# A change to a kernel

A Trainium2 kernel in Tile. Each change is traced through the code before it is run; then its result is given, and at the end why.

## The inputs

From the reference program:

~~~python
D_MODEL = 1024
BATCH = 1
SEQ = 256
DEPTH = 1
N_META = 16
GRID_W = 64
DN_HEADS = 4
DN_HEAD_DIM = 128
DN_WIDTH = DN_HEADS * DN_HEAD_DIM
DN_CHUNK = 64
CONV_W = 5
AT_Q_HEADS = 8
AT_KV_HEADS = 2
AT_HEAD_DIM = 64
AT_WIDTH = AT_Q_HEADS * AT_HEAD_DIM
AT_KV_WIDTH = AT_KV_HEADS * AT_HEAD_DIM
Q_BLOCK = 128
ROPE_THETA = 10000.0
ROPE_AXIS_DIM = AT_HEAD_DIM // 2
D_FF = 4 * D_MODEL
EPS = 1e-6
MIX_WIDTH = DN_WIDTH + AT_WIDTH
IN_SIZES = (DN_WIDTH, DN_WIDTH, DN_WIDTH, DN_WIDTH, 2 * DN_HEADS, 2 * DN_HEADS, AT_WIDTH, AT_KV_WIDTH, AT_KV_WIDTH)
IN_COLS = 4 * DN_WIDTH + 4 * DN_HEADS + AT_WIDTH + 2 * AT_KV_WIDTH
DEPTH_2 = 2
N_A_LAYERS = max(1, DEPTH_2 // 2)
N_B_LAYERS = DEPTH_2 - N_A_LAYERS
A_HEADS = D_MODEL // 128
A_HEAD_DIM = 64
A_V_DIM = 2 * A_HEAD_DIM
A_QK_WIDTH = A_HEADS * 2 * A_HEAD_DIM
A_V_WIDTH = A_HEADS * A_V_DIM
LAMBDA_INIT_BASE = 0.8
LAMBDA_INIT_AMP = 0.6
LAMBDA_INIT_RATE = 0.3
ROPE_THETA_2 = 500000.0
ROT_DIM = A_HEAD_DIM // 4
def setup_inputs(seed=0):
    out = dict(first_inputs(seed))
    for name, value in second_inputs(seed + 1).items():
        if name != "x":
            out[name + "_2"] = value
    return out
def setup_inputs(seed=0):
    import zlib
    import numpy as np
    out = dict(_drawn_inputs(seed))
    spreads = {}
    factors = {'dn_out_norm': 2.982,
     'q_norm': 8.0,
     'k_norm': 8.0,
     'norm_mix_post': 3.178,
     'norm_mlp_pre': 3.674,
     'norm_mlp_post': 3.456,
     'a_lambda_q2_2': 8.0,
     'a_lambda_k2_2': 8.0,
     'a_subln_g_2': 4.716,
     'kv_norm_g_2': 5.83,
     'mix_pre_g_2': 3.784,
     'mix_post_g_2': 3.576,
     'ffn_pre_g_2': 3.168,
     'ffn_post_g_2': 4.707,
     'a_lambda_q1_2': 64.0,
     'a_lambda_k1_2': 8.0}
    for name, (base, spread) in spreads.items():
        noise = np.random.default_rng([zlib.crc32(name.encode()), seed]).standard_normal(out[name].shape)
        drawn = base * np.exp(spread * noise) if base else spread * noise
        out[name] = __import__('jax').numpy.asarray(drawn.astype(out[name].dtype))
    for name, factor in factors.items():
        out[name] = (out[name] * factor).astype(out[name].dtype)
    return out
~~~

## The kernel

This version passes the check below. Parts that the changes do not touch are left out, as marked.

~~~python
from contextlib import ExitStack, contextmanager
import numpy as np
import concourse.bass as bass
import concourse.tile as tile
from concourse import mybir
F32 = mybir.dt.float32
F32R = mybir.dt.float32r
BF16 = mybir.dt.bfloat16
AF = mybir.ActivationFunctionType
ALU = mybir.AluOpType
AX = mybir.AxisListType
PSUM = bass.MemoryType.PSUM
NOSYNC = mybir.DependencyInfo(mybir.DependencyClass.NoSync, mybir.DependencyReason.DATA)
LNEXP, SILU = "natural_log_exp_and_others", "silu_and_others"
P = 128
NM = 16
NR = 256
NT = NM + NR
KT = 8
DH = 4
NEG = -1.0e30
EPS = 1e-6
LEVELS = (1, 2, 4, 8, 16, 32, 64)
UNIT = 1024
def _pack(c):
    off, at = {}, 0
    for k, v in c.items():
        off[k] = (at, v.shape[1])
        at += v.shape[1]
    return np.ascontiguousarray(np.concatenate([np.asarray(v) for v in c.values()], 1)), off
def _constants():
# ... lines 32 to 36 left out
    mix = {
# ... lines 38 to 40 left out
        "off": 1.0 - eye, "pick": np.tile(np.arange(7) == 3, (P, 1)) * 1.0,
# ... lines 42 to 48 left out
    rows, cols = np.divmod(np.arange(NR), 64)
# ... lines 50 to 71 left out
    return packs
def _stationary(w, rows=None, cols=None):
    w = np.asarray(w)
    if rows is not None:
        w = w[rows]
    if cols is not None:
        w = w[:, cols]
    k, m = w.shape
    t = w.reshape(k // P, P, m // P, P).transpose(1, 2, 0, 3).reshape(P, -1, UNIT)
    return np.ascontiguousarray(t.transpose(1, 0, 2))
def _moving(w):
    w = np.asarray(w)
    k, m = w.shape
    t = w.reshape(k // P, P, m // 512, 512).transpose(1, 2, 0, 3).reshape(P, -1, UNIT)
    return np.ascontiguousarray(t.transpose(1, 0, 2))
_GAINS = ["norm_mix_pre", "norm_mix_post", "norm_mlp_pre", "norm_mlp_post", "mix_pre_0", "mix_post_0",
          "ffn_pre_0", "ffn_post_0", "kv_norm", "mix_pre_1", "mix_post_1", "ffn_pre_1", "ffn_post_1"]
def _vectors(I):
# ... lines 90 to 96 left out
    c["qn"] = np.tile(I["q_norm"][0], 2)[:, None]
    c["kn"] = np.tile(I["k_norm"][0], 2)[:, None]
    c["dno"] = I["dn_out_norm"][0][:, None]
    c["sub"] = I["a_subln_g_2"][0][:, None]
    c["alog"] = np.broadcast_to(I["a_log"][0].reshape(1, 8), (P, 8))
    c["dtb"] = np.broadcast_to(I["dt_bias"][0].reshape(1, 8), (P, 8))
    for n, k in (("lq", "q"), ("lk", "k")):
        v = np.stack([I[f"a_lambda_{k}1_2"][0], I[f"a_lambda_{k}2_2"][0]], 1)
        c[n] = np.concatenate([v, np.zeros_like(v)], 0)
    return _pack(c)
def _prepare(I):
    I = {k: np.asarray(v) for k, v in I.items()}
    packs = _constants()
    packs["vecs"] = _vectors(I)
    h = np.concatenate([I["meta_tokens"], I["x"][0]], 0)
    w_in = I["w_in"][0]
    dn, at0 = np.arange(512), 2048 + 16
    pair = np.concatenate([np.concatenate([np.arange(64) + 64 * j, np.arange(64) + 64 * (4 + j)]) for j in range(4)])
    cols = np.concatenate([512 + dn, dn, 1024 + dn, at0 + 512 + np.arange(256), at0 + pair, 1536 + dn])
    qkv, kv, bq = I["a_w_qkv_2"][0], I["kv_w_2"], I["b_w_q_2"][0]
    inter = lambda n, w: np.concatenate([np.concatenate([np.arange(P) + P * j, w + np.arange(P) + P * j]) for j in range(n)])
    A = {
        "hT": np.ascontiguousarray(h.T.reshape(KT, P, NT).transpose(1, 0, 2)),
        "w_ba": np.ascontiguousarray(w_in[:, 2048:2064].reshape(KT, P, 16).transpose(1, 0, 2).reshape(P, 128)),
        "w_in": _stationary(w_in, cols=cols),
        "w_out_a": _stationary(I["w_out"][0], rows=512 + pair), "w_out_d": _stationary(I["w_out"][0], rows=dn),
        "w_up": _stationary(I["w_up"][0]), "w_down": _stationary(I["w_down"][0]),
        "w_qk": _stationary(qkv, cols=inter(KT, 1024)), "w_v": _moving(qkv[:, 2048:]),
        "w_o": _stationary(I["a_w_o_2"][0]),
        "kv_v": _moving(kv[:, 1024:]),
        "kq": _stationary(np.concatenate([kv[:, :1024], bq], 1), cols=inter(KT, 1024)),
        "b_o": _stationary(I["b_w_o_2"][0]),
    }
    for l in (0, 1):
        A[f"gu{l}"] = _stationary(I["ffn_w_gate_up_2"][l], cols=inter(22, 2816))
        A[f"fd{l}"] = _stationary(I["ffn_w_down_2"][l])
    A.update({n: p for n, (p, _) in packs.items()})
    return A, {n: o for n, (_, o) in packs.items()}
class _Feed:
    def __init__(self, b, names):
        self.b = b
        self.todo = [(n, u) for n in names for u in range(b.I[n].shape[0])]
        self.loaded, self.parts = [], None
        self.at = UNIT
        self.count = 0
    def load(self):
        b = self.b
        if self.todo:
            name, u = self.todo.pop(0)
            raw = b.wraw.tile([P, UNIT], F32, tag="raw", name="raw")
            b.nc.sync.dma_start(raw, b.I[name][u])
            self.loaded.append(raw)
    def take(self, n):
        b = self.b
        if self.at == UNIT:
            self.load()
            raw = self.loaded.pop(0)
            hi = b.wsp.tile([P, UNIT], F32R, tag="whi", name="whi")
            lo = b.wsp.tile([P, UNIT], F32R, tag="wlo", name="wlo")
            b.nc.scalar.copy(hi, raw)
            self.count += 1
            eng = b.nc.gpsimd if b.share and self.count % b.share == 0 else b.nc.vector
            eng.tensor_sub(lo, raw, hi.bitcast(F32))
            self.parts = (hi, lo)
            self.at = 0
        at = self.at
        self.at += n
        return tuple(t[:, at:at + n] for t in self.parts)
class _Net:
    def __init__(self, ctx, tc, I, off, names):
        self.tc, self.nc, self.I, self.off = tc, tc.nc, I, off
        pool = lambda n, bufs, **k: ctx.enter_context(tc.tile_pool(name=n, bufs=bufs, **k))
        self.cp = pool("cp", 1)
        self.wraw = pool("wraw", 4)
        self.wsp = pool("wsp", 3)
        self.pacc = pool("pacc", 2, space=PSUM)
        self.x = self.cp.tile([P, KT, NT], F32, name="x")
        self.share = 0
        self.tabs = {}
        self.since = []
        self.hold = None
        self.load(self.cp, "vecs")
        self.feed = _Feed(self, names)
        for j in range(0, KT, 2):
            self.nc.sync.dma_start(self.x[:, j:j + 2], I["hT"][:, j:j + 2])
            if j < 4:
                self.feed.load()
        self.load(self.cp, "c_base")
        self.table(LNEXP)
    def load(self, pool, name):
        t = pool.tile([P, self.I[name].shape[1]], F32, name=name)
        self.nc.sync.dma_start(t, self.I[name])
        for k, (a, w) in self.off[name].items():
            self.tabs[k] = t[:, a:a + w]
    def c(self, n):
        return self.tabs[n]
    def v(self, n, j=0):
        return self.tabs[n][:, j:j + 1]
    @contextmanager
    def stage(self, name, bufs, banks, alias={}):
        tc = self.tc
        with tc.tile_pool(name=name, bufs=1) as sb, tc.tile_pool(name=name + "_ps", bufs=1, space=PSUM) as ps:
            self.sb, self.ps, self.bufs, self.banks, self.alias = sb, ps, bufs, banks, alias
            yield sb
    def t(self, tag, n=NR, dt=F32):
        tag = self.alias.get(tag, tag)
        w, bufs = self.bufs[tag]
        return self.sb.tile([P, w], dt, tag=tag, name=tag, bufs=bufs)[:, :n]
    def pt(self, tag, n=512):
        return self.ps.tile([P, 512], F32, tag=tag, name=tag, bufs=self.banks[tag])[:, :n]
    def one(self, n, name):
        return self.sb.tile([P, n], F32, name=name)
    def acc(self):
        return self.pacc.tile([P, 512], F32, tag="acc", name="acc")
    def pair(self, n=NR, tag="pair"):
        t = self.t(tag, 2 * n, F32R)
        return t[:, :n], t[:, n:]
    def table(self, name):
        ins = self.nc.scalar.preload_act_table_set(name)
        for i in self.since:
            self.tc.add_manual_dep(ins.ins, i.ins.name, NOSYNC, reason="table set")
        self.since, self.loaded = [], ins
    def act(self, out, src, fn, **k):
        with self.tc.issue_after(self.loaded.ins):
            self.since.append(self.nc.scalar.activation(out, src, fn, **k))
    def mm(self, out, l, r, start=True, stop=True):
        return self.nc.tensor.matmul(out, l, r, start=start, stop=stop)
    def mm3(self, out, w, a, start, stop):
        (wh, wl), (ah, al) = w, a
        i = self.mm(out, wh, ah, start, False)
        if start and self.hold is not None:
            self.tc.add_manual_dep(i.ins, self.hold.ins.name, NOSYNC, reason="kept for later")
        self.mm(out, wh, al, False, False)
        self.mm(out, wl, ah, False, stop)
    def project(self, feed, acts, n):
        out = self.acc()[:, :n]
        for k, a in enumerate(acts):
            self.mm3(out, feed.take(P), a, k == 0, k == len(acts) - 1)
        return out
    def split(self, hi, lo, src):
        self.nc.scalar.copy(hi, src)
        self.nc.vector.tensor_sub(lo, src, hi.bitcast(F32))
    def transpose(self, out, src):
        n = src.shape[0]
        self.nc.tensor.transpose(out, src, self.c("ident")[:n, :n])
    def rsqrt(self, ss, n, d, out=None, tags=("ln", "y0", "vv")):
        V, S = self.nc.vector, self.nc.scalar
        parts = ss.shape[0]
        ln, y, v = (self.t(t, n)[:parts] for t in tags)
        r = ln if out is None else out
        self.act(ln, ss, AF.Ln, bias=self.c("eps")[:parts], scale=1.0 / d)
        S.activation(v, ss, AF.Identity, bias=self.c("eps")[:parts], scale=1.0 / d)
        self.act(y, ln, AF.Exp, scale=-0.5)
        S.activation(ln, y, AF.Square)
        V.scalar_tensor_tensor(ln, ln, -0.5, v, ALU.mult, ALU.mult)
        V.scalar_tensor_tensor(r, ln, 1.5, y, ALU.add, ALU.mult)
        return r
    def total(self, sq, n, w="ones", tag=None):
        ps = self.pt(tag or ("tot" if "tot" in self.banks else "dn"), n)
        self.mm(ps, self.c(w), sq)
        return ps
    def squares(self, ss, j, src, n):
        if j == 0:
            self.nc.scalar.activation(ss, src, AF.Square)
        else:
            sq = self.t("sq", n)
            self.nc.scalar.activation(sq, src, AF.Square)
            self.nc.vector.tensor_add(ss, ss, sq)
    def norm_in(self, gains, tok):
        nc = self.nc
        n = tok.stop - tok.start
        outs = [[self.pair(n) for _ in range(KT)] for _ in gains]
        ss = self.t("ss", n)
        for j in range(KT):
            xj = self.x[:, j, tok]
            for g, o in zip(gains, outs):
                hi, lo = o[j]
                nc.scalar.activation(hi, xj, AF.Copy, scale=self.v(g, j))
                nc.vector.scalar_tensor_tensor(lo, xj, self.v(g, j), hi.bitcast(F32), ALU.mult, ALU.subtract)
            self.squares(ss, j, xj, n)
        r = self.cp.tile([P, NT], F32, tag="r", name="r", bufs=1)[:, :n]
        self.rsqrt(self.total(ss, n), n, 1024, out=r)
        return outs, r
    def residual(self, feed, acts, gain, scale=None, part=None):
        nc = self.nc
        tok = slice(NM, NT)
        ms = [self.t("m", 2 * NR) for _ in range(KT // 2)]
        m = [ms[j // 2][:, j % 2 * NR:(j % 2 + 1) * NR] for j in range(KT)]
        ss = self.t("ss", NR)
        for j in range(KT):
            ps = self.project(feed, acts, NR)
            if part is not None:
                nc.vector.tensor_add(m[j], ps, part[j])
            elif scale is not None:
                nc.vector.tensor_mul(m[j], ps, scale)
            else:
                nc.scalar.copy(m[j], ps)
            self.squares(ss, j, m[j], NR)
        r = self.rsqrt(self.total(ss, NR), NR, 1024)
        for j in range(KT):
            t = self.t("mr")
            nc.vector.scalar_tensor_tensor(t, m[j], self.v(gain, j), r, ALU.mult, ALU.mult)
            nc.vector.tensor_add(self.x[:, j, tok], self.x[:, j, tok], t)
    NORM = {"ss": (NT, 1), "sq": (NT, 2), "ln": (NT, 2), "y0": (NT, 2), "vv": (NT, 2),
            "m": (512, 4), "mr": (NR, 2)}
    def mix(self, feed):
        bufs = dict(self.NORM, pair=(2 * NT, 8), apair=(512, 4), cs=(NT, 4), cy=(NT, 2), dn=(512, 26), sx=(512, 10), mt=(P, 6),
                    az=(NT, 3), ash=(NT, 1), aq=(NT, 2), pr=(NT, 3), pts=(3 * P, 2), mx=(1, 4), sm=(1, 4))
        del bufs["m"]
        with self.stage("mix", bufs, {"dn": 2, "sc": 1, "as": 1, "apt": 1, "apo": 1}, {"m": "dn", "prm": "pair"}) as sb:
            self.load(sb, "c_mix")
            self.share = 2
            self._mix(feed, sb)
            self.share = 0
    def _mix(self, feed, sb):
        nc = self.nc
        V, S, G = nc.vector, nc.scalar, nc.gpsimd
        tiles = ((0, NM), (NM, P), (NM + P, P))
        dn = lambda: self.t("dn", 512)
        (a,), r = self.norm_in(["norm_mix_pre"], slice(0, NT))
        areal = [(h[:, NM:], l[:, NM:]) for h, l in a]
        wba = self.one(P, "wba")
        nc.sync.dma_start(wba, self.I["w_ba"])
        wbh = sb.tile([P, P], F32R, name="wbh")
        wbl = sb.tile([P, P], F32R, name="wbl")
        self.split(wbh, wbl, wba)
        lv = {}
        for s in LEVELS:
            lv[s] = sb.tile([P, 2, P], BF16, name=f"lev{s}")
        src = [dn() for _ in range(4)]
        for q in range(4):
            w = min(512, 256 * len(LEVELS) - 512 * q)
            nc.sync.dma_start(src[q][:, :w], self.I["c_lev"][:, 512 * q:512 * q + w])
            for e in range(w // 256):
                G.tensor_copy(lv[LEVELS[2 * q + e]].rearrange("p d f -> p (d f)"), src[q][:, 256 * e:256 * (e + 1)])
        pads = []
        for q in range(2):
# ... lines 334 to 337 left out
        def conv_tile(n, cj, out):
            ps = self.project(feed, a, NT)
            pad = pads[n % 2]
            V.tensor_mul(pad[:, 2:NT + 2], ps, r)
            y = self.t("cy", NT)
            w = lambda q: self.v("conv", cj * 5 + q)
            V.tensor_scalar(y, pad[:, 0:NT], w(0), None, ALU.mult)
            for q in range(1, 5):
                V.scalar_tensor_tensor(y, pad[:, q:q + NT], w(q), y, ALU.mult, ALU.add)
            self.act(out, y, AF.Silu)
            return out
        self.table(SILU)
        kT = sb.tile([P, DH, NT], F32, name="kT")
        qT = sb.tile([P, DH, NT], F32, name="qT")
# ... lines 352 to 355 left out
        vs = [conv_tile(j, 8 + j, self.t("cs", NT)) for j in range(DH)]
# ... lines 357 to 380 left out
        self.act(e, t0, AF.Exp, scale=-1.0)
# ... lines 382 to 391 left out
        pt = psg[:, 32:56].rearrange("p (t f) -> p t f", t=3)
# ... lines 393 to 406 left out
        def norms(srcs, n, d):
            ps = self.pt("dn")[:DH, :n]
            for h in range(DH):
                self.mm(ps, self.c("pick")[:, 3 - h:7 - h], srcs[h], h == 0, h == DH - 1)
            return self.rsqrt(ps, n, d)
        def spread(rs, h, n):
            ps = self.pt("dn", n)
            self.mm(ps, self.c("ident")[:DH, h:h + 1].to_broadcast([DH, P]), rs)
            return ps
        for src, c in ((kT, 1.0), (qT, float(P) ** -0.5)):
# ... lines 417 to 426 left out
        H = [slice(h * P, (h + 1) * P) for h in range(DH)]
        def natural(src, t):
            o, n = tiles[t]
            ps = self.pt("dn")
            for h in range(DH):
                self.transpose(ps[:n, H[h]], src(h)[:, o:o + n])
            d = dn()
            S.copy(d[:n], ps[:n])
            return d
        QE, PT, LT, T, U, X, size = {}, {}, {}, {}, {}, {}, {}
        kk, qk = {}, {}
# ... lines 438 to 448 left out
            V.tensor_mul(v8(kk), v8(ps), row(self.c("off")[:n, :n], n, n, 8))
# ... lines 450 to 467 left out
                V.tensor_mul(h4(kk[t]), h4(ps), row(self.c("off"), P, P))
# ... lines 469 to 522 left out
        sx = lambda: self.t("sx", 512)
# ... lines 524 to 536 left out
        def scan(pairs, tag, last):
            R = {}
# ... lines 539 to 570 left out
        KD = {}
# ... lines 572 to 577 left out
        vn = [natural(lambda h: vs[h], t) for t in range(3)]
# ... lines 579 to 593 left out
        self.table(SILU)
        sz = []
        for j in range(DH):
            ps = self.project(feed, areal, NR)
            z = self.t("cs", NR)
            V.tensor_mul(z, ps, r[:, NM:])
            self.act(z, z, AF.Silu)
            sz.append(z)
        self.table(LNEXP)
        part = []
        for j in range(KT):
            if j % 2 == 0:
                pm = self.t("prm", 512)
            part.append(pm[:, j % 2 * NR:(j % 2 + 1) * NR])
            S.copy(part[j], self.project(feed, axial, NR))
        self.hold = None
        o4 = lambda tl, t: tl[:, :, t * P:(t + 1) * P]
        od = qT[:, :, :NR]
        sq = [dn()[:, :NR] for h in range(DH)]
        for d, t in second:
            ps = self.pt("dn")
# ... lines 615 to 618 left out
        for h in range(DH):
            S.activation(sq[h], od[:, h], AF.Square)
        rs = norms(sq, NR, P)
        delta = []
        for h in range(DH):
            V.scalar_tensor_tensor(sz[h], sz[h], self.c("dno"), od[:, h], ALU.mult, ALU.mult)
            V.tensor_mul(od[:, h], sz[h], spread(rs, h, NR))
            delta.append(self.pair(tag="dn"))
            self.split(*delta[-1], od[:, h])
        self.residual(feed, delta, "norm_mix_post", part=part)
    def axial(self, feed, a, areal, r, tiles):
        nc = self.nc
        V, S, G = nc.vector, nc.scalar, nc.gpsimd
        swap = [(p + 16) % 32 for p in range(32)]
        def heads(n, gain, tok, keep):
            acts, rr = (a, r) if n == NT else (areal, r[:, NM:])
            z = self.t("az", n)
            V.tensor_mul(z, self.project(feed, acts, n), rr)
            sq = self.t("sq", n)
            S.activation(sq, z, AF.Square)
            rs = self.rsqrt(self.total(sq, n, "bones", "as"), n, 64)
            V.scalar_tensor_tensor(z, z, self.c(gain), rs, ALU.mult, ALU.mult)
            sh = self.t("ash", n)
            V.stream_shuffle(sh, z, swap)
            V.tensor_mul(keep, z, self.c("cosa")[:, tok])
            G.tensor_mul(sh, sh, self.c("sina")[:, tok])
            V.tensor_add(keep, keep, sh)
            return keep
        ak = heads(NT, "kn", slice(0, NT), self.one(NT, "ak"))
        avz = self.t("az", NT)
        V.tensor_mul(avz, self.project(feed, a, NT), r)
        av = self.one(3 * P, "avn")
        ps = self.pt("apt")
        for t, (o, n) in enumerate(tiles):
            self.transpose(ps[:n, t * P:(t + 1) * P], avz[:, o:o + n])
        S.copy(av[:NM, 0:P], ps[:NM, 0:P])
        S.copy(av[:, P:3 * P], ps[:, P:3 * P])
        out = []
        for j in range(4):
            aq = heads(NR, "qn", slice(NM, NT), self.t("aq"))
            po = self.pt("apo")
            for kv in range(2):
                hp = slice(kv * 64, kv * 64 + 64)
                for qt in range(2):
                    o = po[hp, qt * P:(qt + 1) * P]
                    ps = self.pt("as", NT)
                    self.mm(ps, aq[hp, qt * P:(qt + 1) * P], ak[hp])
                    mx, sm = self.t("mx", 1), self.t("sm", 1)
                    V.tensor_reduce(mx, ps, AX.X, ALU.max)
                    V.tensor_scalar(mx, mx, -0.125, None, ALU.mult)
                    pr = self.t("pr", NT)
                    self.act(pr, ps, AF.Exp, bias=mx, scale=0.125, accum_out=sm)
                    V.reciprocal(sm, sm)
                    V.tensor_scalar(pr, pr, sm, None, ALU.mult)
                    pt = self.pt("apt")
                    self.transpose(pt[:, :P], pr[:, NM:NM + P])
                    self.transpose(pt[:, P:2 * P], pr[:, NM + P:])
                    self.transpose(pt[:NM, 2 * P:3 * P], pr[:, :NM])
                    sa = self.t("pts", 3 * P)
                    S.copy(sa[:, :2 * P], pt[:, :2 * P])
                    V.tensor_copy(sa[:NM, 2 * P:], pt[:NM, 2 * P:3 * P])
                    self.mm(o, av[:, P + kv * 64:P + kv * 64 + 64], sa[:, :P], True, False)
                    self.mm(o, av[:, 2 * P + kv * 64:2 * P + kv * 64 + 64], sa[:, P:2 * P], False, False)
                    self.mm(o, av[:NM, kv * 64:kv * 64 + 64], sa[:NM, 2 * P:], False, True)
            z = self.t("az")
            S.copy(z, po[:, :NR])
            out.append(self.pair(tag="apair"))
            self.split(*out[-1], z)
        return out
    def mlp(self, feed):
        nc = self.nc
        with self.stage("mlp", dict(self.NORM, pair=(512, 40), h=(NR, 2)), {"tot": 2}):
            (a,), r = self.norm_in(["norm_mlp_pre"], slice(NM, NT))
            r2 = self.one(NR, "r2")
            nc.vector.tensor_mul(r2, r, r)
            hid = []
            for j in range(32):
                ps = self.project(feed, a, NR)
                h = self.t("h")
                nc.scalar.activation(h, ps, AF.Relu)
                nc.vector.tensor_mul(h, h, h)
                hid.append(self.pair())
                self.split(*hid[-1], h)
            self.residual(feed, hid, "norm_mlp_post", r2)
    def swiglu(self, feed, l):
        nc = self.nc
        with self.stage(f"ffn{l}", dict(self.NORM, pair=(512, 30), h=(NR, 2), gt=(NR, 2)), {"tot": 2}):
            (a,), r = self.norm_in([f"ffn_pre_{l}"], slice(NM, NT))
            self.table(SILU)
            hid = []
            for j in range(22):
                pg = self.project(feed, a, NR)
                t = self.t("gt")
                nc.vector.tensor_mul(t, pg, r)
                self.act(t, t, AF.Silu)
                pu = self.project(feed, a, NR)
                h = self.t("h")
                nc.vector.tensor_mul(h, pu, t)
                hid.append(self.pair())
                self.split(*hid[-1], h)
            self.table(LNEXP)
            self.residual(feed, hid, f"ffn_post_{l}", r)
    def values(self, feed, a, r):
        nc = self.nc
        psr = self.pt("tot")
        for t in range(2):
            self.mm(psr[:, t:t + 1], r[0:1, t * P:(t + 1) * P], self.c("ones")[0:1, 0:1])
        rc = self.one(2, "rcol")
        nc.vector.tensor_copy(rc, psr[:, 0:2])
        out = [[self.t("vn", 512) for cb in range(2)] for t in range(2)]
        for cb in range(2):
            ps = [self.acc(), self.acc()]
            for k in range(KT):
                wh, wl = feed.take(512)
                for t in range(2):
                    ah, al = (p[:, t * P:(t + 1) * P] for p in a[k])
                    self.mm(ps[t], ah, wh, k == 0, False)
                    self.mm(ps[t], al, wh, False, False)
                    self.mm(ps[t], ah, wl, False, k == KT - 1)
            for t in range(2):
                nc.scalar.activation(out[t][cb], ps[t], AF.Copy, scale=rc[:, t:t + 1])
        return out
    def diff(self, feed):
        bufs = dict(self.NORM, pair=(512, 8), hp=(512, 8), vn=(512, 4), qk=(NR, 6), dsh=(NR, 2), dp=(3 * P, 6),
                    dat=(3 * P, 2), of=(NR, 2), dmx=(4, 4), dsm=(4, 4))
        with self.stage("diff", bufs, {"ds": 3, "dpt": 1, "do": 1, "tot": 1}) as sb:
            self.load(sb, "c_diff")
            self._diff(feed, sb)
    def _diff(self, feed, sb):
        nc = self.nc
        V, S, G = nc.vector, nc.scalar, nc.gpsimd
        (a,), r = self.norm_in(["mix_pre_0"], slice(NM, NT))
        idb = self.idb = self.cp.tile([P, P], BF16, name="idb")
        ngb = sb.tile([P, P], BF16, name="ngb")
        V.tensor_copy(idb, self.c("ident"))
        V.tensor_copy(ngb, self.c("negb"))
        lam, nlam, g8 = self.one(2, "lam"), self.one(1, "nlam"), self.one(1, "g8")
        V.tensor_mul(lam, self.c("lq"), self.c("lk"))
        ps = self.pt("tot", 2)
        self.mm(ps, self.c("ones"), lam)
        self.act(lam, ps, AF.Exp)
        V.tensor_sub(nlam, lam[:, 1:2], lam[:, 0:1])
        V.tensor_scalar(nlam, nlam, -0.2, None, ALU.add)
        V.tensor_scalar(g8, self.c("sub"), 0.8, None, ALU.mult)
        cr, sr = self.one(NR, "cr"), self.one(NR, "sr")
        V.tensor_mul(cr, self.c("cosd"), r)
        V.tensor_mul(sr, self.c("sind"), r)
        swap = [p ^ 8 if p < 16 else p for p in range(32)]
        def rot():
            ps = self.project(feed, a, NR)
            o, sh = self.t("qk"), self.t("dsh")
            V.tensor_mul(o, ps, cr)
            V.stream_shuffle(sh, ps, swap)
            G.tensor_mul(sh, sh, sr)
            G.tensor_add(o, o, sh)
            return o
        v = self.values(feed, a, r)
        hl = []
        for j in range(KT):
            q, k = rot(), rot()
            pt = self.pt("dpt")
            sc = [self.pt("ds") for _ in range(2)]
            mx, sm = self.t("dmx", 4), self.t("dsm", 4)
            pr = [self.t("dp", 3 * P) for _ in range(2)]
            for e in range(2):
                hp = slice(e * 64, e * 64 + 64)
                for qt in range(2):
                    o, n, i = qt * P, P * (qt + 1), 2 * qt + e
                    s = sc[e][:, o:o + n]
                    self.mm(s, q[hp, o:o + P], k[hp, :n], True, False)
                    self.mm(s[:, n - P:], idb, ngb, False, True)
                    V.tensor_reduce(mx[:, i:i + 1], s, AX.X, ALU.max)
            V.tensor_scalar(mx, mx, -0.125, None, ALU.mult)
            for e in range(2):
                for qt in range(2):
                    o, n, i = qt * P, P * (qt + 1), 2 * qt + e
                    self.act(pr[e][:, o:o + n], sc[e][:, o:o + n], AF.Exp, bias=mx[:, i:i + 1], scale=0.125,
                             accum_out=sm[:, i:i + 1])
            V.reciprocal(sm, sm)
# ... lines 798 to 810 left out
            self.mm(po[:, P:], v[1][cb][:, o:o + P], at[:, 2 * P:], False, True)
            of, sq = self.t("of"), self.t("sq")
            V.tensor_copy(of, po)
            S.activation(sq, of, AF.Square)
            rs = self.rsqrt(self.total(sq, NR), NR, P)
            V.scalar_tensor_tensor(of, of, g8, rs, ALU.mult, ALU.mult)
            hl.append(self.pair(tag="hp"))
            self.split(*hl[-1], of)
        self.residual(feed, hl, "mix_post_0")
    def stick(self, feed):
        bufs = dict(self.NORM, pair=(512, 16), hp=(512, 8), vn=(512, 4), qk=(NR, 6), zz=(3 * P, 3), sl=(3 * P, 3),
                    sp=(3 * P, 3), sat=(3 * P, 3), of=(NR, 2))
        with self.stage("stick", bufs, {"sz": 2, "sc": 2, "so": 1, "tot": 1}) as sb:
            self.load(sb, "c_stick")
            self._stick(feed, sb)
    def _stick(self, feed, sb):
        nc = self.nc
        V, S, G = nc.vector, nc.scalar, nc.gpsimd
        (ak, aq), r = self.norm_in(["kv_norm", "mix_pre_1"], slice(NM, NT))
        ngs = sb.tile([P, P], BF16, name="ngs")
        V.tensor_copy(ngs, self.c("negs"))
        v = self.values(feed, ak, r)
        hl = []
        for j in range(KT):
            k, q = self.t("qk"), self.t("qk")
            V.tensor_mul(k, self.project(feed, ak, NR), r)
            V.scalar_tensor_tensor(q, self.project(feed, aq, NR), 0.125, r, ALU.mult, ALU.mult)
            po = self.pt("so")
            for e in range(2):
                hp = slice(e * 64, e * 64 + 64)
                zt = self.pt("sz", 3 * P)
                self.mm(zt[:, :NR], k[hp, :P], q[hp])
                self.mm(zt[:, NR:], k[hp, P:], q[hp, P:])
                z, L, sp = self.t("zz", 3 * P), self.t("sl", 3 * P), self.t("sp", 3 * P)
                S.copy(z, zt)
                S.activation(L, z, AF.Abs)
                self.act(L, L, AF.Exp, scale=-1.0)
                self.act(L, L, AF.Ln, bias=self.c("one"))
                V.scalar_tensor_tensor(sp, z, 0.0, L, ALU.max, ALU.add)
                for o in (0, 2 * P):
                    G.tensor_mul(sp[:, o:o + P], sp[:, o:o + P], self.c("strict"))
                ct = self.pt("sc", 3 * P)
                self.mm(ct[:, :NR], self.c("ntrib"), sp[:, :NR], True, False)
                self.mm(ct[:, P:NR], self.c("nones"), sp[:, NR:], False, False)
                self.mm(ct[:, :P], self.idb, ngs, False, True)
                self.mm(ct[:, NR:], self.c("ntrib"), sp[:, NR:], True, False)
                self.mm(ct[:, NR:], self.idb, ngs, False, True)
                at = self.t("sat", 3 * P)
                V.tensor_add(at, z, ct)
                self.act(at, at, AF.Exp)
                cb, o = divmod((2 * j + e) * 64, 512)
                self.mm(po[hp, :NR], v[0][cb][:, o:o + 64], at[:, :NR], True, False)
                self.mm(po[hp, P:NR], v[1][cb][:, o:o + 64], at[:, NR:], False, True)
            of = self.t("of")
            V.tensor_copy(of, po[:, :NR])
            hl.append(self.pair(tag="hp"))
            self.split(*hl[-1], of)
        self.residual(feed, hl, "mix_post_1")
_ORDER = ["w_in", "w_out_a", "w_out_d", "w_up", "w_down", "w_v", "w_qk", "w_o", "gu0", "fd0", "kv_v", "kq", "b_o", "gu1", "fd1"]
def program(tc, I, out, off):
    with ExitStack() as ctx:
        b = _Net(ctx, tc, I, off, _ORDER)
        feed = b.feed
        b.mix(feed)
        b.mlp(feed)
        b.diff(feed)
        b.swiglu(feed, 0)
        b.stick(feed)
        b.swiglu(feed, 1)
        b.nc.sync.dma_start(out, b.x[:, :, NM:])
def kernel(**inputs):
    import concourse.bacc as bacc
    from concourse.bass_utils import run_bass_kernel_spmd
    arrays, off = _prepare(inputs)
    nc = bacc.Bacc("TRN2", target_bir_lowering=False, num_devices=1)
    aps = {n: nc.dram_tensor(n, a.shape, mybir.dt.from_np(a.dtype), kind="ExternalInput").ap() for n, a in arrays.items()}
    out = nc.dram_tensor("out", (P, KT, NR), F32, kind="ExternalOutput").ap()
    with tile.TileContext(nc) as tc:
        program(tc, aps, out, off)
    r = run_bass_kernel_spmd(nc, [arrays], core_ids=[0])
    return np.ascontiguousarray(r.results[0]["out"].transpose(2, 1, 0).reshape(1, NR, KT * P))
~~~

## The check

Each version is built for the chip and then run in the instruction-level simulator with its race detector on. The run must end, and the outputs must be finite and agree with the reference within bounds. A version can fail by a data race, a semaphore race, a deadlock, NaN or inf, wrong values, a read of memory that it has not written, or a refusal by the build. The simulator fills memory that was never written with NaN and refuses most reads of bytes that still belong to an earlier tile. Tile gives a tile its slot at its first write; tiles of one tag take their slots in the order in which the code first writes them, while other ready work may be reordered; a deadlock over slots is found when the kernel is built.

## Change 1, to the kernel above

~~~diff
--- before.py
+++ after.py
@@ -114,7 +114,7 @@
     pair = np.concatenate([np.concatenate([np.arange(64) + 64 * j, np.arange(64) + 64 * (4 + j)]) for j in range(4)])
     cols = np.concatenate([512 + dn, dn, 1024 + dn, at0 + 512 + np.arange(256), at0 + pair, 1536 + dn])
     qkv, kv, bq = I["a_w_qkv_2"][0], I["kv_w_2"], I["b_w_q_2"][0]
-    inter = lambda n, w: np.concatenate([np.concatenate([np.arange(P) + P * j, w + np.arange(P) + P * j]) for j in range(n)])
+    inter = lambda n, w, b=P: np.concatenate([np.concatenate([np.arange(b) + b * j, w + np.arange(b) + b * j]) for j in range(n)])
     A = {
         "hT": np.ascontiguousarray(h.T.reshape(KT, P, NT).transpose(1, 0, 2)),
         "w_ba": np.ascontiguousarray(w_in[:, 2048:2064].reshape(KT, P, 16).transpose(1, 0, 2).reshape(P, 128)),
@@ -124,7 +124,7 @@
         "w_qk": _stationary(qkv, cols=inter(KT, 1024)), "w_v": _moving(qkv[:, 2048:]),
         "w_o": _stationary(I["a_w_o_2"][0]),
         "kv_v": _moving(kv[:, 1024:]),
-        "kq": _stationary(np.concatenate([kv[:, :1024], bq], 1), cols=inter(KT, 1024)),
+        "kq": _stationary(np.concatenate([kv[:, :1024], bq], 1), cols=inter(KT // 2, 1024, 2 * P)),
         "b_o": _stationary(I["b_w_o_2"][0]),
     }
     for l in (0, 1):
@@ -135,7 +135,7 @@
 class _Feed:
     def __init__(self, b, names):
         self.b = b
-        self.todo = [(n, u) for n in names for u in range(b.I[n].shape[0])]
+        self.todo = [(n, u) for n, *cut in names for u in range(b.I[n].shape[0])[slice(*cut) if cut else slice(None)]]
         self.loaded, self.parts = [], None
         self.at = UNIT
         self.count = 0
@@ -163,8 +163,8 @@
         self.at += n
         return tuple(t[:, at:at + n] for t in self.parts)
 class _Net:
-    def __init__(self, ctx, tc, I, off, names):
-        self.tc, self.nc, self.I, self.off = tc, tc.nc, I, off
+    def __init__(self, ctx, tc, I, out, off, names):
+        self.tc, self.nc, self.I, self.out, self.off = tc, tc.nc, I, out, off
         pool = lambda n, bufs, **k: ctx.enter_context(tc.tile_pool(name=n, bufs=bufs, **k))
         self.cp = pool("cp", 1)
         self.wraw = pool("wraw", 4)
@@ -175,6 +175,7 @@
         self.tabs = {}
         self.since = []
         self.hold = None
+        self.ready, self.entry = [], None
         self.load(self.cp, "vecs")
         self.feed = _Feed(self, names)
         for j in range(0, KT, 2):
@@ -229,6 +230,8 @@
         self.mm(out, wh, al, False, False)
         self.mm(out, wl, ah, False, stop)
     def project(self, feed, acts, n):
+        if self.ready:
+            return self.ready.pop(0)
         out = self.acc()[:, :n]
         for k, a in enumerate(acts):
             self.mm3(out, feed.take(P), a, k == 0, k == len(acts) - 1)
@@ -252,58 +255,99 @@
         V.scalar_tensor_tensor(r, ln, 1.5, y, ALU.add, ALU.mult)
         return r
     def total(self, sq, n, w="ones", tag=None):
-        ps = self.pt(tag or ("tot" if "tot" in self.banks else "dn"), n)
+        ps = self.pt(tag or ("tot" if "tot" in self.banks else "as"), n)
         self.mm(ps, self.c(w), sq)
         return ps
-    def squares(self, ss, j, src, n):
+    def squares(self, ss, j, src, n, eng=None):
         if j == 0:
             self.nc.scalar.activation(ss, src, AF.Square)
         else:
             sq = self.t("sq", n)
             self.nc.scalar.activation(sq, src, AF.Square)
-            self.nc.vector.tensor_add(ss, ss, sq)
-    def norm_in(self, gains, tok):
-        nc = self.nc
+            (eng or self.nc.vector).tensor_add(ss, ss, sq)
+    def scaled(self, gain, src, n, pair):
+        hi, lo = pair
+        self.nc.scalar.activation(hi, src, AF.Copy, scale=gain)
+        self.nc.vector.scalar_tensor_tensor(lo, src, gain, hi.bitcast(F32), ALU.mult, ALU.subtract)
+        return pair
+    def inner(self, n):
+        t = self.cp.tile([P, 2 * NT], F32R, tag="a", name="a", bufs=KT)
+        return t[:, :n], t[:, n:2 * n]
+    def norm_in(self, gain, tok):
         n = tok.stop - tok.start
-        outs = [[self.pair(n) for _ in range(KT)] for _ in gains]
+        if self.entry is not None:
+            entry, self.entry = self.entry, None
+            return entry
         ss = self.t("ss", n)
+        out = []
         for j in range(KT):
             xj = self.x[:, j, tok]
-            for g, o in zip(gains, outs):
-                hi, lo = o[j]
-                nc.scalar.activation(hi, xj, AF.Copy, scale=self.v(g, j))
-                nc.vector.scalar_tensor_tensor(lo, xj, self.v(g, j), hi.bitcast(F32), ALU.mult, ALU.subtract)
+            out.append(self.scaled(self.v(gain, j), xj, n, self.inner(n)))
             self.squares(ss, j, xj, n)
         r = self.cp.tile([P, NT], F32, tag="r", name="r", bufs=1)[:, :n]
-        self.rsqrt(self.total(ss, n), n, 1024, out=r)
-        return outs, r
-    def residual(self, feed, acts, gain, scale=None, part=None):
+        return out, self.rsqrt(self.total(ss, n), n, 1024, out=r)
+    def residual(self, feed, acts, gain, scale=None, part=None, nxt=None, bank="lin"):
         nc = self.nc
+        V = nc.vector
         tok = slice(NM, NT)
+        nxt = nxt if len(feed.todo) + len(feed.loaded) > len(acts) else None
         ms = [self.t("m", 2 * NR) for _ in range(KT // 2)]
         m = [ms[j // 2][:, j % 2 * NR:(j % 2 + 1) * NR] for j in range(KT)]
         ss = self.t("ss", NR)
+        lin = []
+        if nxt:
+            gg = self.cp.tile([P, KT], F32, tag="gg", name="gg", bufs=1)
+            V.tensor_mul(gg, self.c(gain), self.c(nxt))
+            for j in range(KT):
+                lin.append([self.t("lin", 2 * NR, F32R) for _ in range(2)])
+                self.scaled(self.v(nxt, j), self.x[:, j, tok], NR, [t[:, :NR] for t in lin[j]])
         for j in range(KT):
             ps = self.project(feed, acts, NR)
             if part is not None:
-                nc.vector.tensor_add(m[j], ps, part[j])
+                V.tensor_add(m[j], ps, part[j])
             elif scale is not None:
-                nc.vector.tensor_mul(m[j], ps, scale)
+                V.tensor_mul(m[j], ps, scale)
             else:
                 nc.scalar.copy(m[j], ps)
             self.squares(ss, j, m[j], NR)
+            if nxt:
+                self.scaled(gg[:, j:j + 1], m[j], NR, [t[:, NR:] for t in lin[j]])
+        both = []
+        if nxt:
+            both = [self.pt(bank, 2 * NR) for _ in range(2)]
+            w = [[feed.take(P) for _ in range(KT)] for _ in range(2)]
+            for k0, k1 in ((0, KT - 1), (KT - 1, KT)):
+                for i in range(2):
+                    for k in range(k0, k1):
+                        self.mm3(both[i], w[i][k], lin[k], k == 0, k == KT - 1)
         r = self.rsqrt(self.total(ss, NR), NR, 1024)
+        ss = self.t("ss", NR)
+        pairs = []
         for j in range(KT):
-            t = self.t("mr")
-            nc.vector.scalar_tensor_tensor(t, m[j], self.v(gain, j), r, ALU.mult, ALU.mult)
-            nc.vector.tensor_add(self.x[:, j, tok], self.x[:, j, tok], t)
+            t, xj = self.t("mr"), self.x[:, j, tok]
+            V.scalar_tensor_tensor(t, m[j], self.v(gain, j), r, ALU.mult, ALU.mult)
+            V.tensor_add(xj, xj, t)
+            if nxt:
+                pairs.append(self.scaled(self.v(nxt, j), xj, NR, self.inner(NR)))
+                self.squares(ss, j, xj, NR, nc.gpsimd)
+            else:
+                nc.sync.dma_start(self.out[:, j], xj)
+        if nxt:
+            for ps in both:
+                t = self.cp.tile([P, NR], F32, tag="ready", name="ready", bufs=2)
+                V.tensor_mul(t, ps[:, NR:], r)
+                V.tensor_add(t, t, ps[:, :NR])
+                self.ready.append(t)
+            rn = self.cp.tile([P, NT], F32, tag="r", name="r", bufs=1)[:, :NR]
+            self.entry = pairs, self.rsqrt(self.total(ss, NR), NR, 1024, out=rn)
     NORM = {"ss": (NT, 1), "sq": (NT, 2), "ln": (NT, 2), "y0": (NT, 2), "vv": (NT, 2),
-            "m": (512, 4), "mr": (NR, 2)}
+            "m": (512, 4), "mr": (NR, 2), "lin": (512, 16)}
     def mix(self, feed):
-        bufs = dict(self.NORM, pair=(2 * NT, 8), apair=(512, 4), cs=(NT, 4), cy=(NT, 2), dn=(512, 26), sx=(512, 10), mt=(P, 6),
+        bufs = dict(self.NORM, apair=(512, 4), cs=(NT, 4), cy=(NT, 2), dn=(512, 26), sx=(512, 10), mt=(P, 6),
                     az=(NT, 3), ash=(NT, 1), aq=(NT, 2), pr=(NT, 3), pts=(3 * P, 2), mx=(1, 4), sm=(1, 4))
-        del bufs["m"]
-        with self.stage("mix", bufs, {"dn": 2, "sc": 1, "as": 1, "apt": 1, "apo": 1}, {"m": "dn", "prm": "pair"}) as sb:
+        for n in ("m", "lin", "mr"):
+            del bufs[n]
+        with self.stage("mix", bufs, {"dn": 2, "sc": 1, "as": 1, "apt": 1, "apo": 1}, {"m": "dn", "lin": "dn", "mr": "cy"}) as sb:
             self.load(sb, "c_mix")
             self.share = 2
             self._mix(feed, sb)
@@ -313,7 +357,7 @@
         V, S, G = nc.vector, nc.scalar, nc.gpsimd
         tiles = ((0, NM), (NM, P), (NM + P, P))
         dn = lambda: self.t("dn", 512)
-        (a,), r = self.norm_in(["norm_mix_pre"], slice(0, NT))
+        a, r = self.norm_in("norm_mix_pre", slice(0, NT))
         areal = [(h[:, NM:], l[:, NM:]) for h, l in a]
         wba = self.one(P, "wba")
         nc.sync.dma_start(wba, self.I["w_ba"])
@@ -603,7 +647,7 @@
         part = []
         for j in range(KT):
             if j % 2 == 0:
-                pm = self.t("prm", 512)
+                pm = self.cp.tile([P, 2 * NT], F32, tag="a", name="part", bufs=KT)
             part.append(pm[:, j % 2 * NR:(j % 2 + 1) * NR])
             S.copy(part[j], self.project(feed, axial, NR))
         self.hold = None
@@ -625,7 +669,7 @@
             V.tensor_mul(od[:, h], sz[h], spread(rs, h, NR))
             delta.append(self.pair(tag="dn"))
             self.split(*delta[-1], od[:, h])
-        self.residual(feed, delta, "norm_mix_post", part=part)
+        self.residual(feed, delta, "norm_mix_post", part=part, nxt="norm_mlp_pre", bank="dn")
     def axial(self, feed, a, areal, r, tiles):
         nc = self.nc
         V, S, G = nc.vector, nc.scalar, nc.gpsimd
@@ -687,8 +731,8 @@
         return out
     def mlp(self, feed):
         nc = self.nc
-        with self.stage("mlp", dict(self.NORM, pair=(512, 40), h=(NR, 2)), {"tot": 2}):
-            (a,), r = self.norm_in(["norm_mlp_pre"], slice(NM, NT))
+        with self.stage("mlp", dict(self.NORM, pair=(512, 32), h=(NR, 2)), {"tot": 2, "lin": 2}):
+            a, r = self.norm_in("norm_mlp_pre", slice(NM, NT))
             r2 = self.one(NR, "r2")
             nc.vector.tensor_mul(r2, r, r)
             hid = []
@@ -699,11 +743,11 @@
                 nc.vector.tensor_mul(h, h, h)
                 hid.append(self.pair())
                 self.split(*hid[-1], h)
-            self.residual(feed, hid, "norm_mlp_post", r2)
+            self.residual(feed, hid, "norm_mlp_post", r2, nxt="mix_pre_0")
     def swiglu(self, feed, l):
         nc = self.nc
-        with self.stage(f"ffn{l}", dict(self.NORM, pair=(512, 30), h=(NR, 2), gt=(NR, 2)), {"tot": 2}):
-            (a,), r = self.norm_in([f"ffn_pre_{l}"], slice(NM, NT))
+        with self.stage(f"ffn{l}", dict(self.NORM, pair=(512, 22), h=(NR, 2), gt=(NR, 2)), {"tot": 2, "lin": 2}):
+            a, r = self.norm_in(f"ffn_pre_{l}", slice(NM, NT))
             self.table(SILU)
             hid = []
             for j in range(22):
@@ -717,7 +761,7 @@
                 hid.append(self.pair())
                 self.split(*hid[-1], h)
             self.table(LNEXP)
-            self.residual(feed, hid, f"ffn_post_{l}", r)
+            self.residual(feed, hid, f"ffn_post_{l}", r, nxt=("kv_norm", None)[l])
     def values(self, feed, a, r):
         nc = self.nc
         psr = self.pt("tot")
@@ -739,7 +783,7 @@
                 nc.scalar.activation(out[t][cb], ps[t], AF.Copy, scale=rc[:, t:t + 1])
         return out
     def diff(self, feed):
-        bufs = dict(self.NORM, pair=(512, 8), hp=(512, 8), vn=(512, 4), qk=(NR, 6), dsh=(NR, 2), dp=(3 * P, 6),
+        bufs = dict(self.NORM, hp=(512, 8), vn=(512, 4), qk=(NR, 6), dsh=(NR, 2), dp=(3 * P, 6),
                     dat=(3 * P, 2), of=(NR, 2), dmx=(4, 4), dsm=(4, 4))
         with self.stage("diff", bufs, {"ds": 3, "dpt": 1, "do": 1, "tot": 1}) as sb:
             self.load(sb, "c_diff")
@@ -747,7 +791,7 @@
     def _diff(self, feed, sb):
         nc = self.nc
         V, S, G = nc.vector, nc.scalar, nc.gpsimd
-        (a,), r = self.norm_in(["mix_pre_0"], slice(NM, NT))
+        a, r = self.norm_in("mix_pre_0", slice(NM, NT))
         idb = self.idb = self.cp.tile([P, P], BF16, name="idb")
         ngb = sb.tile([P, P], BF16, name="ngb")
         V.tensor_copy(idb, self.c("ident"))
@@ -772,10 +816,11 @@
             G.tensor_mul(sh, sh, sr)
             G.tensor_add(o, o, sh)
             return o
-        v = self.values(feed, a, r)
         hl = []
         for j in range(KT):
             q, k = rot(), rot()
+            if j == 0:
+                v = self.values(feed, a, r)
             pt = self.pt("dpt")
             sc = [self.pt("ds") for _ in range(2)]
             mx, sm = self.t("dmx", 4), self.t("dsm", 4)
@@ -816,9 +861,9 @@
             V.scalar_tensor_tensor(of, of, g8, rs, ALU.mult, ALU.mult)
             hl.append(self.pair(tag="hp"))
             self.split(*hl[-1], of)
-        self.residual(feed, hl, "mix_post_0")
+        self.residual(feed, hl, "mix_post_0", nxt="ffn_pre_0", bank="ds")
     def stick(self, feed):
-        bufs = dict(self.NORM, pair=(512, 16), hp=(512, 8), vn=(512, 4), qk=(NR, 6), zz=(3 * P, 3), sl=(3 * P, 3),
+        bufs = dict(self.NORM, pair=(512, 8), hp=(512, 8), vn=(512, 4), qk=(NR, 6), zz=(3 * P, 3), sl=(3 * P, 3),
                     sp=(3 * P, 3), sat=(3 * P, 3), of=(NR, 2))
         with self.stage("stick", bufs, {"sz": 2, "sc": 2, "so": 1, "tot": 1}) as sb:
             self.load(sb, "c_stick")
@@ -826,15 +871,21 @@
     def _stick(self, feed, sb):
         nc = self.nc
         V, S, G = nc.vector, nc.scalar, nc.gpsimd
-        (ak, aq), r = self.norm_in(["kv_norm", "mix_pre_1"], slice(NM, NT))
+        ak, r = self.norm_in("kv_norm", slice(NM, NT))
+        aq = [self.scaled(self.v("mix_pre_1", j), self.x[:, j, NM:], NR, self.pair()) for j in range(KT)]
         ngs = sb.tile([P, P], BF16, name="ngs")
         V.tensor_copy(ngs, self.c("negs"))
-        v = self.values(feed, ak, r)
-        hl = []
+        hl, ks, qs = [], [], []
         for j in range(KT):
-            k, q = self.t("qk"), self.t("qk")
-            V.tensor_mul(k, self.project(feed, ak, NR), r)
-            V.scalar_tensor_tensor(q, self.project(feed, aq, NR), 0.125, r, ALU.mult, ALU.mult)
+            if j % 2 == 0:
+                for _ in range(2):
+                    ks.append(self.t("qk"))
+                    V.tensor_mul(ks[-1], self.project(feed, ak, NR), r)
+                if j == 0:
+                    v = self.values(feed, ak, r)
+            qs.append(self.t("qk"))
+            V.scalar_tensor_tensor(qs[j], self.project(feed, aq, NR), 0.125, r, ALU.mult, ALU.mult)
+            k, q = ks[j], qs[j]
             po = self.pt("so")
             for e in range(2):
                 hp = slice(e * 64, e * 64 + 64)
@@ -865,11 +916,12 @@
             V.tensor_copy(of, po[:, :NR])
             hl.append(self.pair(tag="hp"))
             self.split(*hl[-1], of)
-        self.residual(feed, hl, "mix_post_1")
-_ORDER = ["w_in", "w_out_a", "w_out_d", "w_up", "w_down", "w_v", "w_qk", "w_o", "gu0", "fd0", "kv_v", "kq", "b_o", "gu1", "fd1"]
+        self.residual(feed, hl, "mix_post_1", nxt="ffn_pre_1", bank="sz")
+_ORDER = [("w_in",), ("w_out_a",), ("w_out_d",), ("w_up",), ("w_down",), ("w_qk", 0, 2), ("w_v",), ("w_qk", 2, None), ("w_o",),
+          ("gu0",), ("fd0",), ("kq", 0, 2), ("kv_v",), ("kq", 2, None), ("b_o",), ("gu1",), ("fd1",)]
 def program(tc, I, out, off):
     with ExitStack() as ctx:
-        b = _Net(ctx, tc, I, off, _ORDER)
+        b = _Net(ctx, tc, I, out, off, _ORDER)
         feed = b.feed
         b.mix(feed)
         b.mlp(feed)
@@ -877,7 +929,6 @@
         b.swiglu(feed, 0)
         b.stick(feed)
         b.swiglu(feed, 1)
-        b.nc.sync.dma_start(out, b.x[:, :, NM:])
 def kernel(**inputs):
     import concourse.bacc as bacc
     from concourse.bass_utils import run_bass_kernel_spmd
~~~

### Trace

1. Hunks in order.
- `inter` gains a block width; `kq` uses `inter(4, 1024, 256)`.
- `_Feed.todo` takes unit slices; `_Net` gains `out`, `ready`, `entry`.
- `project` returns a `ready` tile when one is queued.
- `total` falls back to bank `as`; `squares` takes an engine; `scaled`, `inner` (cp tag `a`, [P,544], 8 slots).
- `norm_in` takes one gain and returns `entry`.
- `residual`: `gg`, 16 `lin` tiles, two PSUM tiles `both`, second `ss`, `ready` (2 slots), `rn` (tag `r`), output DMA per j.
- `NORM` gains `lin`; mix drops `pair`, `mr`, aliases `lin`→`dn`, `mr`→`cy`; `part` moves to tag `a`.
- mlp and swiglu: fewer `pair` slots, PSUM `lin` 2.
- diff and stick: `values` moved, k/q loop changed, banks `ds`, `sz`.
- `_ORDER` sliced; final DMA removed.

2. Does the algebra hold? The new x is x + g·m·r, so W(gn·x_new) = W(gn·x) + r·W(gn·g·m). r is per token column, so it commutes with W. `lin[j]` is [hi tile, lo tile]. Columns :256 hold `v(nxt,j)·x`, columns 256: hold `gg_j·m[j]`. `mm3` unpacks `lin[k]` as (ah, al), each 512 wide. `t = ps[:, NR:]*r + ps[:, :NR]` is that sum, unnormalised like the result of `project` on `a`. The width of `c(gain)` is set in lines of `_vectors` that are left out; `v(gain, j)` indexes it for j = 0..7. The `lin` read of x comes before `V.tensor_add(xj, xj, t)` in the code, on the same tile, so Tile tracks the WAR.

3. Does the feed stay aligned? With K=1024, one 128-column tile is 8×128 = one unit.
- mix residual: 8×4 takes = 4 units (`w_out_d`); then 16 takes = `w_up` 0, 1. mlp j=0, 1 pop them, j=2 takes unit 2.
- mlp: 8×32 takes = 32 units; then `w_qk` 0, 1 = q0, k0, popped by `rot(), rot()`. `values` makes 16 takes of 512 = 8 units of `w_v`; j=1 resumes at `w_qk` 2, and j=7 ends at 15.
- diff → `gu0` 0, 1 = gate 0, up 0, popped as `pg`, `pu`.
- ffn0: 8×22 = 176 takes = 22 units, ending on a boundary; then `kq` 0, 1.
- `kq` units are k0,k1,q0,q1,k2,k3,q2,q3,… Stick j=0 uses k0, k1 (ready), `kv_v`, q0; j=1 q1; j=2 k2,k3,q2; j=6 k6,k7,q6; j=7 q7. Both ready tiles are k tiles under `kv_norm`, the `nxt` given.
- stick → `gu1` 0, 1.

Every unit meets its consumer.

4. Can the `nxt` guard switch off? The remaining units are far above `len(acts)`: mix >4, mlp 32+16+…>32, ffn0 22+16+…>22, stick 8+44+22>8. For ffn1 `nxt` is None, and eight DMAs `out[:, j]` of [128,256] cover the output, each after its add. `ready` is empty during every residual's own `project`, since the next stage pops both in its first two calls.

5. Weight slots. `w` holds two units, 2 of the 3 slots each of `whi`, `wlo`, until the k=7 matmuls. Those need `lin[7]`, hence `m[7]` and the last projection unit, which is first written earlier in tag order and never waits on these two. No cycle forms.

6. Tag `a`, 8 slots. Mix: 8 tiles, last read in the `sz` projections; then 4 `part` tiles; then 8 `pairs`. `part` is last read by `tensor_add(m[j], ps, part[j])`, which does not depend on `pairs`. In later stages the old 8 are last read by projections that precede the residual (stick: j=6). Only 512 of 544 columns are written and only those are read.

7. Tag `dn` in mix, 26 slots. At the residual: `delta` 4, `lin` 16, `ms` 4 = 24. The four `sq` are released after `norms`, before `delta` is written. Most of the scan's `dn` tiles are in lines left out; the printed residual reads none of them. `mr` needs 256 of `cy`'s 272 columns, and the conv work is over.

8. Single-slot tags. The second `ss` follows the first `total`. The local `r` is an `ln` tile, read until the ready products; the second `rsqrt` takes the other `ln` slot. `rn` needs the old `r`, last read as `scale` in swiglu's `m[j]`, earlier in the chain. `ready` is rewritten one stage after its readers. `qk` in stick holds at most k2, k3, q2 beside the previous k1, q1: 5 of 6.

9. PSUM. `both` is 512 fp32, one bank each. Groups run i=0 k=0..6, i=1 k=0..6, then k=7 for each. The Trainium skill, "PSUM — Partial Sum Buffer", says a group's first matmul clears the written-bits only of its own bank, and the two live tiles have separate banks; `start` is set only at k=0. In mix `both` holds both `dn` banks until r exists, so a `total` on `dn` would block; the fallback is now `as`, and `self.total(ss, NR)` takes that. Diff and stick have `tot`. Bank counts: mlp and ffn 2+2+2 = 6; mix, diff and stick stay at 8.

10. Operands. GpSimd adds `ss` and `sq`, both SBUF, each core on its own partitions. The ready products read one PSUM tensor each. The consumers (`Relu`, `tensor_mul`, `stream_shuffle`) now read SBUF from partition 0 on all inputs. `hi` is written as F32R by ScalarE and `lo` by VectorE, then fed as a 512-wide moving operand, within the limit. `aq` reads x after the update. The Ln/Exp of the last `rsqrt` go through `act`, so the following `table(SILU)` is ordered behind them via `since`.

11. SBUF per partition, limit about 212992 B. Permanent: x 8704, a 17408, ready 2048, gg 32, r 1088, idb 256, wraw 16384, wsp 24576 = 70496, plus `vecs` and `c_base` (left out). New `NORM` = 52800.
- mlp: 52800+65536+2048+1024 = 121408, total 191904.
- stick: 52800+16384+16384+8192+6144+18432+2048 = 120384, total about 191000 plus `c_stick`.
- diff about 102600 plus `c_diff` and ffn about 102000 above the permanent part.
- mix: −17408 (`pair`) +17408 (`a`) −2048 (`mr`) +2048 (`ready`) +32 (`gg`) = +32 B. Its full total cannot be formed, because the constants and some tiles are left out; the printed part is about 203300.

12. Weighing. No fault follows from the printed lines. The riskiest new accesses are the read of `both` after r, closed by the `as` fallback in `total`, and the reordered `kq` stream, closed by `inter(KT // 2, 1024, 2 * P)` with the `("kq", 0, 2)` slice. The doubts left are the 32 B growth of the tight mix stage (a refusal for space) and the `dn` count in unseen lines (a slot deadlock); neither is established. The forecast is a pass.

Verdict before the run: it passes the check (chance of passing: 80 in 100).

### Result

The version passed the check.

## Why change 1 passed

A near version deadlocked:

~~~text
DeadlockException: Deadlock detected!
Tile gg_6561 (needed by I-6562, InstTensorTensor from kernel.py::300) is waiting for a slot of tag 'gg' (without tag= or offset=, a tile's tag is its name) of pool 'cp' (bufs=1); all of that tag's slots are held by gg_4179.
Tile dn_2942 (needed by I-2943, InstMatmult from kernel.py::224) is waiting for a slot of tag 'dn' (without tag= or offset=, a tile's tag is its name) of pool 'mix_ps' (bufs=2); all of that tag's slots are held by dn_2880, dn_2881.
[cut]
~~~

From that version to this one:

~~~diff
--- before.py
+++ after.py
@@ -256,5 +256,5 @@
         return r
     def total(self, sq, n, w="ones", tag=None):
-        ps = self.pt(tag or ("tot" if "tot" in self.banks else "dn"), n)
+        ps = self.pt(tag or ("tot" if "tot" in self.banks else "as"), n)
         self.mm(ps, self.c(w), sq)
         return ps
~~~

The tight place is the PSUM tag `dn` of the mix stage, which has two banks (`"dn": 2`). With `bank="dn"`, `both = [self.pt(bank, 2 * NR) for _ in range(2)]` takes both banks. They are freed only after `V.tensor_mul(t, ps[:, NR:], r)`, and `r` comes from `self.rsqrt(self.total(ss, NR), NR, 1024)`.

The deciding rule comes from the code and the message: a tile waits for a free slot of its tag, so the producer of `r` cannot ask for a tag that `both` fills. The mix stage has no `tot`, and the fallback `else "as"` in `total` gives the sum its own bank. The other stages have `tot`.

The near version kept `else "dn"`. Its message shows `dn_2942`, needed by the matmul I-2943, waiting on tag `dn` of `mix_ps` (bufs=2), held by `dn_2880` and `dn_2881`. These are the sum in `total` and the two `both` tiles: the holders carry consecutive numbers, and the 60 numbers between `dn_2881` and `dn_2942` match the 48 matmuls into `both` plus six tiles and instructions for each of the two weight units. The wait of `gg_6561` on `gg_4179` is likely a later stage stalled behind that cycle.

The original kernel also had `else "dn"`, but its `residual` held no `dn` bank across `total`. Tile finds such a deadlock while building, so the near version gave no program. The pass is a simulator result; a chip was not run.

The trace in hindsight. The forecast was right. Step 9 decided it: `both` fills the two `dn` banks until `r` exists, and `total` falls back to `as`.

Step 6, "Only 512 of 544 columns are written": the first eight `a` tiles in mix come from `inner(272)` and write all 544.

Step 8, "`ready` is rewritten one stage after its readers": it is rewritten in the same stage as its readers, in the `residual` at that stage's end, which still follows them.

Step 11, "the printed part is about 203300": the printed tiles sum to about 201200; the other 2200 or so matches the two `pads`, whose shape is left out.

Steps 2 (width of `c(gain)`), 7 (the scan's `dn` tiles) and 11 (constants) rested on left-out lines. The pass settles both doubts of step 12: mix fits in SBUF and 26 `dn` slots suffice.

To carry over. When a change keeps PSUM tiles alive until a later value exists, list every tile allocated on the way to that value, default tags in helpers included. Check that none of them asks for a tag whose slots the held tiles fill.
